# Transformer block with recurrent heads, sparse attention, gated merge and feed-forward

A Trainium2 kernel in Tile, and a series of changes to it. Each change is traced through the code, then its result is given.

The kernel normalises and transposes the input into a high and a low part, `UTH` and `UTL`, and forms each large projection from three partial products with `mm3`. Weights stream through the three-slot "raw" tag, are split by ScalarE and by VectorE or GpSimd, and are consumed in the order in which they were added. In the first main phase `driver` interleaves a dense generator, which makes the tiles of `order_b1`, with a second one that runs the gates and four recurrent heads; the yields of the second set how many dense steps are issued in between. Work left over from one head waits in the list `other` and is taken up one entry per chunk of a later head. Tile derives the waits between engines from tile accesses and from slot reuse, and later phases do the sparse attention, the merge and the feed-forward layer.

## The inputs

The reference program's inputs, by name, type and shape:

~~~text
x: float32 [1, 1024, 1024]
g_norm_mix: float32 [1, 1024]
w_in: float32 [1, 1024, 5408]
b_in: float32 [1, 5408]
b_fgate: float32 [1, 4]
conv_qk: float32 [1, 4, 1024]
g_mlstm_head: float32 [1, 512]
pe_cmp: float32 [1, 2, 32, 64]
w_cmp1: float32 [1, 2, 2048, 128]
w_cmp2: float32 [1, 2, 128, 64]
rel_bias: float32 [32, 8]
w_branch: float32 [1, 2, 512, 1024]
w_out: float32 [1, 1024, 1024]
g_norm_ffn: float32 [1, 1024]
w_gate: float32 [1, 1024, 2816]
w_up: float32 [1, 1024, 2816]
w_down: float32 [1, 2816, 1024]
g_final: float32 [1024]
~~~

## The kernel

This version passes the check below. Parts that the changes do not touch are left out, as marked.

~~~python
from contextlib import ExitStack
import concourse.bass as bass
import concourse.tile as tile
from concourse import mybir
from concourse._compat import with_exitstack
from concourse.masks import make_identity
F32 = mybir.dt.float32
F32R = mybir.dt.float32r
AF = mybir.ActivationFunctionType
ALU = mybir.AluOpType
PSUM = bass.MemoryType.PSUM
P = 128
T = 1024
NT = 8
D = 1024
KT = 8
MH = 4
MD = 128
NH = 8
HD = 64
NCMP = 63
NFF = 22
FFG = (4, 4, 4, 4, 3, 3)
C_MQ, C_MK, C_MV, C_MO, C_MI, C_MF = 0, 512, 1024, 1536, 2048, 2052
C_NQ, C_KV, C_NG, C_MG = 2056, 2568, 3336, 3360
C_KC, C_VC, C_KS, C_VS, C_KW, C_VW = (C_KV + 128 * j for j in range(6))
R_MQ, R_MO, R_NQ, R_KV, R_MG, R_CV, R_GH, R_PE, N_ROW = 0, 12, 16, 20, 26, 42, 74, 78, 110
RW = 1920
FX = 1152
NEG = -1.0e30
EPS = 1.0e-6
MM = 216.0
def cast32(ap):
    return ap.bitcast(F32)
@with_exitstack
def body(ctx, tc, a, out, stop=None, dbg=None):
# ... lines 37 to 40 left out
    con = ctx.enter_context(tc.tile_pool(name="con", bufs=1))
    wpl = ctx.enter_context(tc.tile_pool(name="wpl", bufs=1))
    cst = con.tile([P, 3, P], F32, name="cst")
# ... lines 44 to 46 left out
    eps = con.tile([P, 1], F32, name="eps")
    nc.vector.memset(eps, EPS)
    warm = con.tile([P, 1], F32, name="warm")
    nc.scalar.activation(warm, eps, AF.Sqrt)
    att_stack = ctx.enter_context(ExitStack())
    att = att_stack.enter_context(tc.tile_pool(name="att", bufs=1, side="right"))
    UTH = con.tile([P, KT, T], F32R, name="UTH")
    UTL = con.tile([P, KT, T], F32R, name="UTL")
    GT = att.tile([P, NT, 32], F32, name="GT")
    VHL = att.tile([P, NT, 4, P], F32R, name="VHL")
    VHC = att.tile([64, 2, P], F32R, name="VHC")
    KHC = att.tile([P, 2, 64], F32R, name="KHC")
    KLC = att.tile([64, 2, 64], F32R, name="KLC")
    COLS = con.tile([P, N_ROW], F32, name="COLS")
    NQB = con.tile([P, 4], F32, name="NQB")
    BF = att.tile([P, MH], F32, name="BF")
    GCOL = att.tile([P, 32], F32, name="GCOL")
    ECOL = att.tile([P, 32], F32, name="ECOL")
# ... lines 65 to 76 left out
    class Stream:
        def __init__(self):
            self.jobs = []
            self.raw = {}
            self.res = {}
            self.nd = 0
            self.ns = 0
        def add(self, src, shape, dst):
            self.jobs.append((src, shape, dst))
            return len(self.jobs) - 1
        def dma(self, upto):
            while self.nd <= min(upto, len(self.jobs) - 1):
                src, (n, m), _ = self.jobs[self.nd]
                t = wpl.tile([P, T], F32, name=f"raw{self.nd}", tag="raw", bufs=3)
                v = t[:, 0:n * m].rearrange("p (n m) -> p n m", n=n)
                col = 0
                for s in (src if isinstance(src, list) else [src]):
                    w = s.shape[-1]
                    nc.sync.dma_start(v[:, :, col:col + w], s)
                    col += w
                self.raw[self.nd] = v
                self.nd += 1
        def split(self, upto, pool=False):
            while self.ns <= min(upto, len(self.jobs) - 1):
                n = self.ns
                self.dma(n)
                v = self.raw.pop(n)
                dst = self.jobs[n][2]
                if dst is None:
                    hi = wpl.tile([P, KT, P], F32R, name=f"whi{n}", tag="whi", bufs=2)
                    lo = wpl.tile([P, KT, P], F32R, name=f"wlo{n}", tag="wlo", bufs=2)
                else:
                    hi, lo = dst()
                nc.scalar.activation(hi, v, AF.Copy)
                eng = nc.gpsimd if pool else nc.vector
                eng.tensor_tensor(lo, v, cast32(hi), ALU.subtract)
                self.res[n] = (hi, lo)
                self.ns += 1
        def get(self, n):
            self.split(n)
            return self.res.pop(n)
    ws = Stream()
    def wcols(w, c, n=P):
        return w.rearrange("(k p) c -> p k c", p=P)[:, :, c:c + n]
    big = {}
    def split_evict(hi, lo, src):
        nc.scalar.activation(hi, src, AF.Copy)
        nc.vector.tensor_tensor(lo, src, cast32(hi), ALU.subtract)
    def mm3(ps, ah, al, bh, bl, first, last):
        nc.tensor.matmul(ps, ah, bh, start=first, stop=False)
        nc.tensor.matmul(ps, ah, bl, start=False, stop=False)
        nc.tensor.matmul(ps, al, bh, start=False, stop=last)
    def rstd(st, n):
        nc.vector.tensor_scalar(st[:, 0:1], st[:, 0:1], 1.0 / n, EPS, ALU.mult, ALU.add)
        nc.scalar.activation(st[:, 1:2], st[:, 0:1], AF.Sqrt)
        nc.vector.reciprocal(st[:, 2:3], st[:, 1:2])
        nc.vector.scalar_tensor_tensor(st[:, 3:4], st[:, 2:3], st[:, 0:1], st[:, 2:3], ALU.mult, ALU.mult)
        nc.vector.tensor_scalar(st[:, 3:4], st[:, 3:4], -0.5, 1.5, ALU.mult, ALU.add)
        nc.vector.tensor_tensor(st[:, 2:3], st[:, 2:3], st[:, 3:4], ALU.mult)
    win = a["w_in"]
    j_p0 = []
    for k0, n in ((0, 3), (3, 3), (6, 2)):
        def dst(k0=k0, n=n):
            return big["p0h"][:, k0:k0 + n, :], big["p0l"][:, k0:k0 + n, :]
        wk = win.rearrange("(k p) c -> p k c", p=P)[:, k0:k0 + n, :]
        j_p0.append(ws.add([wk[:, :, C_VS:C_VS + P], wk[:, :, C_VW:C_VW + P + 24], wk[:, :, C_MI:C_MI + 8]], (n, 288), dst))
    j_mv = []
    for k0 in range(0, KT, 2):
        def dst(k0=k0):
            return big["mvh"][:, k0:k0 + 2, :], big["mvl"][:, k0:k0 + 2, :]
        wk = win.rearrange("(k p) c -> p k c", p=P)[:, k0:k0 + 2, :]
        j_mv.append(ws.add(wk[:, :, C_MV:C_MV + 512], (2, 512), dst))
    def wu(ap):
        return ws.add(ap, (KT, P), None)
    j_b1 = {}
    order_b1 = [("q", 0), ("k", 0), ("q", 1), ("k", 1), ("o", 0), ("q", 2), ("k", 2), ("o", 1),
                ("q", 3), ("k", 3), ("o", 2), ("kc", 0), ("kc", 1), ("o", 3)]
    colof = {"q": C_MQ, "k": C_MK, "o": C_MO}
    for nm, j in order_b1:
        c = (C_KC, C_VC)[j] if nm == "kc" else colof[nm] + P * j
        j_b1[nm, j] = wu(wcols(win, c))
    order_b2 = [("ks", 0), ("ks", 1), ("nq", 0), ("nq", 1), ("nq", 2), ("nq", 3)]
    for nm, j in order_b2:
        c = (C_KS, C_KW)[j] if nm == "ks" else C_NQ + P * j
        j_b1[nm, j] = wu(wcols(win, c))
    j_mg = [wu(wcols(win, C_MG + P * j)) for j in range(16)]
    wbr = a["w_branch"].rearrange("n (k p) c -> p (n k) c", p=P)
    j_br = [wu(wbr[:, :, P * d:P * d + P]) for d in range(8)]
    def cost_yield(n):
        return n * MM
    def driver(dense, aux):
        live = True
        for c in aux:
            need = 650.0 if c is None else c
            if c is None and not live:
                raise RuntimeError("second stream starved")
            while need > 0 and live:
                try:
                    need -= next(dense)
                except StopIteration:
                    live = False
        for c in dense:
            pass
    with ExitStack() as sa:
        vpool = sa.enter_context(tc.tile_pool(name="vpool", bufs=1, reuse_waits="tile"))
        MV = vpool.tile([P, NT, MH, MD + 1], F32, name="MV")
        pa = ExitStack()
        ap_ = pa.enter_context(tc.tile_pool(name="stA", bufs=1, reuse_waits="tile"))
        psT = pa.enter_context(tc.tile_pool(name="psT", bufs=1, space=PSUM))
        big["p0h"] = ap_.tile([P, KT, 288], F32R, name="p0h", tag="p0h")
        big["p0l"] = ap_.tile([P, KT, 288], F32R, name="p0l")
        big["mvh"] = ap_.tile([P, KT, 512], F32R, name="mvh")
        big["mvl"] = ap_.tile([P, KT, 512], F32R, name="mvl")
        gB = ap_.tile([P, D], F32, name="gB")
        BB = ap_.tile([P, 288], F32, name="BB")
        BV = ap_.tile([P, 512], F32, name="BV")
        xt = {}
        def load_x(i):
            xt[i] = ap_.tile([P, D], F32, name=f"x{i}", tag="x", bufs=4)
            nc.sync.dma_start(xt[i], a["x"][P * i:P * i + P, :])
        load_x(0)
        nc.sync.dma_start(gB, a["g_norm_mix"].partition_broadcast(P))
        nc.sync.dma_start(cst, a["cst"].rearrange("p (n c) -> p n c", n=3))
        bin_ = a["b_in"]
        ws.dma(j_p0[-1])
        load_x(1)
        load_x(2)
        nc.gpsimd.dma_start(BB[:, 0:128], bin_[C_VS:C_VS + P].partition_broadcast(P))
        nc.gpsimd.dma_start(BB[:, 128:280], bin_[C_VW:C_VW + 152].partition_broadcast(P))
        nc.gpsimd.dma_start(BB[:, 280:288], bin_[C_MI:C_MI + 8].partition_broadcast(P))
        nc.gpsimd.dma_start(BV, bin_[C_MV:C_MV + 512].partition_broadcast(P))
        rows = ap_.tile([N_ROW, P], F32, name="rows")
        rv = lambda v, n: v.rearrange("(n c) -> n c", c=P)
        nc.gpsimd.dma_start(rows[0:16, :], rv(bin_[0:2048], 16))
        nc.gpsimd.dma_start(rows[16:20, :], rv(bin_[C_NQ:C_NQ + 512], 4))
        nc.gpsimd.dma_start(rows[20:26, :], rv(bin_[C_KV:C_KV + 768], 6))
        nc.gpsimd.dma_start(rows[26:42, :], rv(bin_[C_MG:C_MG + 2048], 16))
# ... lines 214 to 219 left out
        def norm(i):
            st = ap_.tile([P, 4], F32, name=f"st{i}", tag="st", bufs=3)
            x_ = xt[i]
            sq = ap_.tile([P, D], mybir.dt.bfloat16, name=f"sq{i}", tag="sq", bufs=1)
            nc.scalar.activation(sq, xt[i], AF.Square, accum_out=st[:, 0:1])
            rstd(st, D)
            nc.vector.scalar_tensor_tensor(x_, xt[i], st[:, 2:3], gB, ALU.mult, ALU.mult)
            xs[i] = x_
            if i + 3 < NT:
                load_x(i + 3)
        def trans(i):
            pt = psT.tile([P, KT, P], F32, name=f"pt{i}", tag="pt", bufs=2)
            for k in range(KT):
                nc.tensor.transpose(pt[:, k, :], xs[i][:, P * k:P * k + P], ident)
            cs = slice(P * i, P * i + P)
            split_evict(UTH[:, :, cs], UTL[:, :, cs], pt)
        def p0(i):
            ps = psT.tile([P, 512], F32, name=f"p0_{i}", tag="D", bufs=3)
            cs = slice(P * i, P * i + P)
            for k in range(KT):
                mm3(ps[:, 0:288], UTH[:, k, cs], UTL[:, k, cs], big["p0h"][:, k, :], big["p0l"][:, k, :], k == 0, k == KT - 1)
            vt = ap_.tile([P, 256], F32, name=f"vt{i}", tag="vt", bufs=2)
            nc.vector.tensor_tensor(vt, ps[:, 0:256], BB[:, 0:256], ALU.add)
            nc.vector.tensor_tensor(GT[:, i, :], ps[:, 256:288], BB[:, 256:288], ALU.add)
            v4 = vt.rearrange("p (n d) -> p n d", n=4)
            split_evict(VHL[:, i, :, 0:64], VHL[:, i, :, 64:128], v4)
        def mv(i):
            ps = psT.tile([P, 512], F32, name=f"mv_{i}", tag="D", bufs=3)
            cs = slice(P * i, P * i + P)
            for k in range(KT):
                mm3(ps, UTH[:, k, cs], UTL[:, k, cs], big["mvh"][:, k, :], big["mvl"][:, k, :], k == 0, k == KT - 1)
            nc.vector.tensor_tensor(MV[:, i, :, 0:MD], ps.rearrange("p (h d) -> p h d", h=MH),
                                    BV.rearrange("p (h d) -> p h d", h=MH), ALU.add)
        norm(0)
        ws.split(j_p0[-1])
        trans(0)
        norm(1)
        for i in range(NT):
            if i + 1 < NT:
                trans(i + 1)
            p0(i)
            if i + 2 < NT:
                norm(i + 2)
            if i == 0:
                ws.split(j_mv[-1])
            else:
                mv(i - 1)
            if i == 3:
                ws.dma(j_b1["q", 1])
            if i == 6:
                ws.split(j_b1["q", 0])
        ws.split(j_b1["k", 0])
        mv(NT - 1)
        pm = psT.tile([P, 512], F32, name="pm", tag="X", bufs=1)
# ... lines 274 to 286 left out
        bp = pb_.enter_context(tc.tile_pool(name="stB", bufs=1, reuse_waits="tile"))
        psB = pb_.enter_context(tc.tile_pool(name="psB", bufs=1, space=PSUM, reuse_waits="tile"))
        qT, kT, sO = {}, {}, {}
        ready = set()
        def fm_tile(n, psp, dtag, dbufs, evict, pool=False, deep=False, mark=False):
            wh, wl = ws.get(n)
            for half in range(2):
                ps = psp.tile([P, 512], F32, name=f"d{n}_{half}", tag=dtag, bufs=dbufs)
# ... lines 295 to 308 left out
        def b_tile(nm, j):
            n = j_b1[nm, j]
            if nm in ("q", "k"):
                tt = j + (4 if nm == "k" else 0)
                pad = bp.tile([P, T + 3], F32, name=f"pad{nm}{j}", tag="pad", bufs=2)
                nc.gpsimd.memset(pad[:, 0:3], 0.0)
                acc = bp.tile([P, T], F32, name=f"{nm}T{j}", tag=nm + "T", bufs=2)
                def evict(ps, half):
                    nc.scalar.activation(pad[:, 3 + 512 * half:515 + 512 * half], ps, AF.Identity,
                                         bias=COLS[:, tt:tt + 1])
                    w = lambda i: COLS[:, R_CV + 8 * i + tt:R_CV + 8 * i + tt + 1]
                    z0 = 512 * half
                    av = acc[:, z0:z0 + 512]
                    nc.vector.tensor_scalar(av, pad[:, z0:z0 + 512], w(0), None, ALU.mult)
                    for i in range(1, 4):
                        nc.vector.scalar_tensor_tensor(av, pad[:, z0 + i:z0 + i + 512], w(i), av, ALU.mult, ALU.add)
                    if nm == "k" and half == 1:
                        nc.scalar.activation(qT[j], qT[j], AF.Silu)
                        nc.scalar.activation(acc, acc, AF.Silu)
                (qT if nm == "q" else kT)[j] = acc
            elif nm == "o":
                so = bp.tile([P, T], F32, name=f"so{j}", tag="so", bufs=1)
                sO[j] = so
                def evict(ps, half):
                    nc.scalar.activation(so[:, 512 * half:512 * half + 512], ps, AF.Identity,
                                         bias=COLS[:, R_MO + j:R_MO + j + 1])
                    if half == 1:
                        nc.scalar.activation(so, so, AF.Sigmoid)
            else:
                def evict(ps, half):
                    st = bp.tile([P, 512], F32, name=f"kcs{j}{half}", tag="kcs", bufs=2)
                    rr = R_KV + j
                    nc.scalar.activation(st, ps, AF.Identity, bias=COLS[:, rr:rr + 1])
                    nc.gpsimd.dma_start(d_kc[j][:, 512 * half:512 * half + 512], st)
            yield from fm_tile(n, psB, "D", 2, evict, pool=True)
            ready.add((nm, j))
        def b_dense():
            for nm, j in order_b1:
                yield from b_tile(nm, j)
        relt = bp.tile([33, NH], F32, name="relt")
        nc.vector.memset(relt, 1.0)
        nc.scalar.dma_start(relt[0:32, :], a["rel_bias"])
        def gates():
            gall = [bp.tile([P, NT, MD + 1], F32, name=f"gall{z}", tag="nd", bufs=2) for z in range(2)]
            used = []
            def t(nm, n=P):
                used.append(nm)
                z = len(used) - 1
                return gall[z // NT][0:32, z % NT, 0:n]
            pg = psB.tile([P, 512], F32, name="pg", tag="Y", bufs=1)
            gif = bp.tile([P, 2, NT, MH], F32, name="gif")
# ... lines 360 to 370 left out
            nc.scalar.preload_act_table_set("natural_log_exp_and_others")
# ... lines 372 to 389 left out
            pr = psB.tile([P, 512], F32, name="pr", tag="Y", bufs=1)
            nc.tensor.transpose(pr[0:1, 0:32], pk[:, 0:1], ident[0:32, 0:32])
            nc.tensor.transpose(pr[0:1, 32:64], pk[:, 1:2], ident[0:32, 0:32])
            rw = bp.tile([1, 64], F32, name="g_rw")
            mp = bp.tile([1, 9, 4], F32, name="g_mp")
# ... lines 395 to 400 left out
            pc = psB.tile([P, 512], F32, name="pc", tag="Y", bufs=1)
# ... lines 402 to 412 left out
            pq = psB.tile([P, 512], F32, name="pq", tag="Y", bufs=1)
# ... lines 414 to 418 left out
            yield 2600.0
        def rel_rows():
            for s in range(4):
                sl = slice(480 * s, 480 * s + 480)
                OH = bp.tile([33, 480], F32, name=f"OH{s}", tag="OH", bufs=2)
                nc.sync.dma_start(OH, a["oh"][:, sl])
                pb = psB.tile([P, 512], F32, name=f"pb{s}", tag="Y", bufs=1)
                nc.tensor.matmul(pb[0:NH, 0:480], relt, OH, start=True, stop=True)
                rrow = bp.tile([NH, 480], F32, name=f"rrow{s}", tag="rrow", bufs=2)
                nc.vector.tensor_copy(rrow, pb[0:NH, 0:480])
                nc.gpsimd.dma_start(d_row[:, sl], rrow)
                yield 2600.0
            for h in range(NH):
                nc.gpsimd.dma_start(d_rep[h], d_row[h, :].partition_broadcast(P))
                yield 650.0
        MBS = {}
        def core_load(h):
            MB = bp.tile([P, NT, P], F32, name=f"MB{h}", tag="MB", bufs=2)
            SB = bp.tile([P, NT, P], F32, name=f"SB{h}", tag="SB", bufs=2)
            for d_, s_ in ((d_M, MB), (d_S, SB)):
                r0 = d_[h:h + 1, :]
                nc.sync.dma_start(s_, bass.AP(tensor=r0.tensor, offset=r0.offset, ap=[[0, P], [4 * P, NT], [1, P]]))
            MBS[h] = MB, SB
        def core(h, other):
            MB, SB = MBS[h]
            while ("k", h) not in ready:
                yield None
            q3 = qT[h].rearrange("p (c t) -> p c t", c=NT)
            k3 = kT[h].rearrange("p (c t) -> p c t", c=NT)
            dec = bp.tile([P, NT], F32, name=f"dec{h}", tag="dec", bufs=2)
# ... lines 449 to 451 left out
            nd = bp.tile([P, NT, MD + 1], F32, name=f"nd{h}", tag="nd", bufs=2)
            ss = bp.tile([P, 4, NT], F32, name=f"ss{h}", tag="ss", bufs=2)
            CN = bp.tile([P, MD + 1], F32, name=f"CN{h}", tag="CN", bufs=2)
            PT, KW = {}, {}
            def st_a(c):
                pa_ = psB.tile([P, 512], F32, name=f"pa{h}_{c}", tag="A", bufs=2)
                nc.tensor.matmul(pa_[:, 0:128], k3[:, c, :], q3[:, c, :], start=True, stop=True)
                nc.tensor.transpose(pa_[:, 128:256], k3[:, c, :], ident)
                E_ = bp.tile([P, P], F32, name=f"E{h}_{c}", tag="E", bufs=2)
                nc.scalar.activation(E_, MB[:, c, :], AF.Exp, bias=GCOL[:, 4 * c + h:4 * c + h + 1])
                PT[c] = bp.tile([P, P], F32, name=f"PT{h}_{c}", tag="PT", bufs=3)
                KW[c] = bp.tile([P, P], F32, name=f"KW{h}_{c}", tag="KW", bufs=3)
                nc.vector.tensor_tensor(PT[c], pa_[:, 0:128], E_, ALU.mult)
                nc.vector.tensor_scalar(KW[c], pa_[:, 128:256], E_[:, 127:128], None, ALU.mult)
            def st_b(c):
                pn = psB.tile([P, 512], F32, name=f"pn{h}_{c}", tag="B", bufs=2)
                v_ = MV[:, c, h, :]
                nc.tensor.matmul(pn[:, 0:MD + 1], PT[c], v_, start=True, stop=(c == 0))
                if c > 0:
                    nc.tensor.matmul(pn[:, 0:MD + 1], SB[:, c, :], CN, start=False, stop=True)
                if c < NT - 1:
                    pu = psB.tile([P, 512], F32, name=f"pu{h}_{c}", tag="C", bufs=1)
                    nc.tensor.matmul(pu[:, 0:MD + 1], KW[c], v_, start=True, stop=True)
                    if c == 0:
                        nc.vector.tensor_copy(CN, pu[:, 0:MD + 1])
# ... lines 477 to 479 left out
            def squares(c):
                j_ = bp.tile([P, P], mybir.dt.bfloat16, name=f"jk{h}{c}", tag="jk", bufs=2)
                nc.scalar.activation(j_, nd[:, c, 0:MD], AF.Square, accum_out=ss[:, 0, c:c + 1])
            yield 3000.0
            for c in range(2):
                st_a(c)
                yield 1300.0
            for c in range(NT):
# ... lines 488 to 492 left out
                yield 2200.0
                if other and other[0][0]():
                    other.pop(0)[1]()
            squares(NT - 1)
            def norm_head():
                den = nd[:, :, MD]
                t0, t1, t2 = ss[:, 1, :], ss[:, 2, :], ss[:, 3, :]
                nc.vector.scalar_tensor_tensor(t0, den, -1.0, den, ALU.mult, ALU.max)
                nc.vector.tensor_tensor(t0, t0, ECOL[:, h:32:4], ALU.max)
                nc.vector.reciprocal(t0, t0)
                nc.vector.tensor_tensor(t1, t0, t0, ALU.mult)
                nc.vector.tensor_tensor(t1, t1, ss[:, 0, :], ALU.mult)
                nc.vector.tensor_scalar(t1, t1, 1.0 / MD, EPS, ALU.mult, ALU.add)
                nc.scalar.activation(t2, t1, AF.Ln)
                nc.scalar.activation(t2, t2, AF.Exp, scale=-0.5)
                ss_ = ss[:, 0, :]
                nc.vector.tensor_tensor(ss_, t2, t2, ALU.mult)
                nc.vector.tensor_tensor(ss_, ss_, t1, ALU.mult)
                nc.vector.tensor_scalar(ss_, ss_, -0.5, 1.5, ALU.mult, ALU.add)
                nc.vector.tensor_tensor(t2, t2, ss_, ALU.mult)
                nc.vector.tensor_tensor(t2, t2, t0, ALU.mult)
            hn = bp.tile([P, NT, MD], F32, name=f"hn{h}", tag="hn", bufs=1)
            ym = bp.tile([P, T], F32, name=f"ym{h}", tag="ym", bufs=1)
            def scale_head():
                nc.vector.tensor_tensor(hn, nd[:, :, 0:MD], ss[:, 3, :, None].to_broadcast([P, NT, MD]), ALU.mult)
            def out_head(half):
                py = psB.tile([P, 512], F32, name=f"py{h}{half}", tag="Y", bufs=1)
                for c in range(4):
                    nc.tensor.transpose(py[:, P * c:P * c + P], hn[:, 4 * half + c, :], ident)
                hs = slice(512 * half, 512 * half + 512)
                nc.vector.scalar_tensor_tensor(ym[:, hs], py, COLS[:, R_GH + h:R_GH + h + 1], sO[h][:, hs], ALU.mult, ALU.mult)
                if half == 1:
                    nc.gpsimd.dma_start(d_ym[h], ym)
            yes = lambda: True
            other.append((yes, norm_head))
            other.append((yes, scale_head))
            ok = lambda: ("o", h) in ready
            other.append((ok, lambda: out_head(0)))
            other.append((ok, lambda: out_head(1)))
        def b_aux():
            rel = rel_rows()
            yes = lambda: True
            other = [(yes, lambda: next(rel)) for z in range(12)]
            yield from gates()
            core_load(0)
            for h in range(MH):
                if h + 1 < MH:
                    core_load(h + 1)
                yield from core(h, other)
            while other:
                if not other[0][0]():
                    yield None
                else:
                    other.pop(0)[1]()
                    yield 2600.0
        driver(b_dense(), b_aux())
# ... lines 549 to 555 left out
    kq = kq_stack.enter_context(tc.tile_pool(name="kq", bufs=1, reuse_waits="tile"))
    KS, QA, FB, FW = {}, {}, {}, {}
    def load_pair(p):
        g = p // 2
        for r in range(2):
            h = 2 * p + r
            q = kq.tile([P, T], F32R, name=f"QA{h}", tag=f"QA{r}", bufs=2)
# ... lines 563 to 565 left out
        if p % 2 == 0:
            for j in range(2):
                kh = kq.tile([P, T], F32R, name=f"KH{g}{j}", tag=f"KH{j}", bufs=1)
                kl = kq.tile([64, T], F32R, name=f"KL{g}{j}", tag=f"KL{j}", bufs=1)
# ... lines 570 to 574 left out
        for r in range(2):
            h = 2 * p + r
            f = kq.tile([P, T], F32, name=f"FB{h}", tag=f"FB{r}", bufs=1)
            w = kq.tile([P, 640], F32, name=f"FW{h}", tag=f"FW{r}", bufs=1)
# ... lines 579 to 582 left out
    with ExitStack() as sb:
        bp = sb.enter_context(tc.tile_pool(name="stB2", bufs=1, reuse_waits="tile"))
        psB = sb.enter_context(tc.tile_pool(name="psB2", bufs=1, space=PSUM, reuse_waits="tile"))
        def b2_dense():
            for nm, j in order_b2:
                n = j_b1[nm, j]
                def evict(ps, half):
                    hs = slice(512 * half, 512 * half + 512)
                    hi = bp.tile([P, 512], F32R, name=f"h{nm}{j}{half}", tag="sh", bufs=2)
                    lo = bp.tile([P, 512], F32R, name=f"l{nm}{j}{half}", tag="sl", bufs=2)
                    if nm == "ks":
                        rr = R_KV + (2, 4)[j]
                        nc.scalar.activation(hi, ps, AF.Identity, bias=COLS[:, rr:rr + 1])
                        nc.vector.scalar_tensor_tensor(lo, ps, COLS[:, rr:rr + 1], cast32(hi), ALU.add, ALU.subtract)
                        dh, dl = d_kh[j], d_kl[j]
                    else:
                        st = bp.tile([P, 512], F32, name=f"s{nm}{j}{half}", tag="st", bufs=2)
                        nc.scalar.activation(st, ps, AF.Identity, bias=NQB[:, j:j + 1], scale=-0.125)
                        nc.vector.tensor_copy(hi, st)
                        nc.vector.tensor_tensor(lo, st, cast32(hi), ALU.subtract)
                        dh, dl = d_qh[j], d_ql[j]
                    nc.gpsimd.dma_start(dh[:, hs], cast32(hi))
                    nc.gpsimd.dma_start(dl[:, hs], cast32(lo))
                yield from fm_tile(n, psB, "D", 2, evict)
                if nm == "nq" and j == 0:
                    load_pair(0)
        def compress():
            w2 = bp.tile([P, 2, P], F32, name="w2")
# ... lines 611 to 615 left out
            for j in range(2):
                KX = bp.tile([P, 2, T], F32, name=f"KX{j}", tag="KX", bufs=1)
                w1 = bp.tile([P, 16, P], F32, name=f"w1{j}", tag="w1", bufs=1)
# ... lines 619 to 624 left out
                fl = bp.tile([P, 16, 2, NCMP], F32, name=f"fl{j}", tag="fl", bufs=1)
# ... lines 626 to 628 left out
                ph = psB.tile([P, 512], F32, name=f"ph{j}", tag="X", bufs=2)
# ... lines 630 to 633 left out
                hs = bp.tile([P, 2 * NCMP], F32, name=f"hs{j}", tag="hs", bufs=2)
                nc.scalar.activation(hs, ph[:, 0:126], AF.Silu)
                yield 1.0
                po = psB.tile([P, 512], F32, name=f"po{j}", tag="X", bufs=2)
                if j == 0:
                    nc.tensor.matmul(po[:, 0:126], w2[:, 0, :], hs, start=True, stop=True)
                    p3 = po[:, 0:126].rearrange("p (g c) -> p g c", g=2)
                    nc.scalar.activation(KHC[:, :, 0:NCMP], p3, AF.Copy)
                    nc.vector.tensor_tensor(KLC[:, :, 0:NCMP], p3[0:64], cast32(KHC)[0:64, :, 0:NCMP], ALU.subtract)
                else:
                    for g in range(2):
                        nc.tensor.matmul(po[0:NCMP, 64 * g:64 * g + 64], hs[:, NCMP * g:NCMP * g + NCMP], w2[:, 1, 0:64], start=True, stop=True)
                    p3 = po[0:NCMP, 0:128].rearrange("p (g d) -> p g d", g=2)
                    nc.scalar.activation(VHC[0:NCMP, :, 0:64], p3, AF.Copy)
# ... lines 648 to 659 left out
    with ExitStack() as sc:
        cp = sc.enter_context(tc.tile_pool(name="stC", bufs=1, reuse_waits="tile"))
        psC = sc.enter_context(tc.tile_pool(name="psC", bufs=1, space=PSUM, reuse_waits="tile"))
        def c_dense():
            for j in range(16):
                def evict(ps, half):
                    hs = slice(512 * half, 512 * half + 512)
                    st = cp.tile([P, 512], F32, name=f"mg{j}{half}", tag="mg", bufs=2)
                    nc.scalar.activation(st, ps, AF.Identity, bias=COLS[:, R_MG + j:R_MG + j + 1])
                    nc.sync.dma_start(d_mg[j][:, hs], st)
                yield from fm_tile(j_mg[j], psC, "D", 1, evict, pool=True, mark=True)
        order = (0, 7, 1, 6, 2, 5, 3, 4)
        units = [(p, i) for p in range(4) for i in order]
        NU = len(units)
        nwin = lambda i: min(i + 1, 5)
        ncmp = lambda i: 8 * i + 7
        SUM, NXT, RS, EX = {}, {}, {}, {}
        fin = {}
        def s_job(u, kind, r):
# ... lines 679 to 681 left out
            if kind == "w" and r == 0:
                NXT[u] = cp.tile([P, 2, 3], F32, name=f"nx{u}", tag="nx", bufs=3)
                SUM[u] = cp.tile([P, 2, 3], F32, name=f"sm{u}", tag="sm", bufs=3)
                RS[u] = cp.tile([P, 2, 3], F32, name=f"rs{u}", tag="rs", bufs=3)
            nx, sm = NXT[u], SUM[u]
            s = psC.tile([P, T], F32, name=f"S{u}{kind}{r}", tag="S", bufs=2)
            if kind == "c":
                n8, nn = 8 * i + 8, ncmp(i)
                e = cp.tile([P, 2, 64], F32, name=f"E{u}c", tag="Ec", bufs=3)
                EX[u, "c"] = e
                for q in range(2):
                    o = s[:, 64 * q:64 * q + n8]
                    nc.tensor.matmul(o, QA[2 * p + q][:, cs], KHC[:, g, 0:n8], start=True, stop=False)
                    nc.tensor.matmul(o, QA[2 * p + q][0:64, cs], KLC[:, g, 0:n8], start=False, stop=True)
                y0 = 31 + 16 * (56 - 8 * i)
                rows_ = [(e[:, q, 0:nn], s[:, 64 * q:64 * q + nn], FB[2 * p + q][:, y0:y0 + 16 * (nn - 1) + 1:16], q, 0)
                         for q in range(2)]
                cost = 4 * 107.0
            else:
# ... lines 701 to 705 left out
                for c0 in range(0, n, 512):
                    m = min(512, n - c0)
                    nc.tensor.matmul(s[:, c0:c0 + m], q_[:, cs], kh[:, k0 + c0:k0 + c0 + m], start=True, stop=False)
                    nc.tensor.matmul(s[:, c0:c0 + m], q_[0:64, cs], kl[:, k0 + c0:k0 + c0 + m], start=False, stop=True)
                    cost += 2 * max(107.0, m / 2.4)
                e = cp.tile([P, T if b == 1 else 640], F32, name=f"E{u}{kind}{r}", tag="E" + kind, bufs=4)
# ... lines 712 to 717 left out
            def low():
                for e_, s_, f_, q, b in rows_:
                    nc.vector.tensor_tensor_reduce(e_, s_, f_, 1.0, 1.0e29, ALU.add, ALU.min, nx[:, q, b:b + 1])
            def exp():
                for e_, s_, f_, q, b in rows_:
                    nc.scalar.activation(e_, e_, AF.Exp, bias=nx[:, q, b:b + 1], scale=-1.0, accum_out=sm[:, q, b:b + 1])
            return cost, low, exp
        def scale(u, part):
# ... lines 726 to 729 left out
            def first():
                nc.vector.tensor_scalar(rs, sm, 1.0e-30, None, ALU.max)
                nc.vector.reciprocal(rs, rs)
                nc.vector.tensor_tensor(rs, rs, gt, ALU.mult)
            def one(b, r):
                n = (ncmp(i), P * (i + 1), P * nwin(i))[b]
                e = EX[u, "c"][:, r, 0:n] if b == 0 else EX[u, "w" if b == 2 else "s", r][:, 0:n]
                nc.vector.tensor_scalar(e, e, RS[u][:, r, b:b + 1], None, ALU.mult)
            todo = [(first, None)]
            for b in ((2, 0) if part == 0 else (1,)):
                for r in range(2):
                    todo.append((lambda b=b, r=r: one(b, r), (u, b) if r == 1 else None))
            return todo
        def t_groups(u):
            p, i = units[u]
            bl = [(2, k) for k in range(nwin(i))]
            gr = [(0, bl[z:z + 2]) for z in range(0, len(bl), 2)] + [(0, [(0, 0)])]
            bl = [(1, k) for k in range(i + 1)]
            gr += [(1, bl[z:z + 2]) for z in range(0, len(bl), 2)]
            return gr
        PO = {}
        def t_job(u, gi, grp, last):
# ... lines 752 to 757 left out
            pt = psC.tile([P, 2, 2 * P], F32, name=f"T{u}_{gi}", tag="T", bufs=2)
# ... lines 759 to 762 left out
            th = cp.tile([P, 2, 2 * P], F32R, name=f"TH{u}_{gi}", tag="TH", bufs=3)
            tl = cp.tile([P, 2, 2 * P], F32R, name=f"TL{u}_{gi}", tag="TL", bufs=3)
            th_, tl_, pt_ = th[0:nr, 0:m], tl[0:nr, 0:m], pt[0:nr, 0:m]
            def high():
                nc.scalar.activation(th_, pt_, AF.Copy)
            def low():
                nc.vector.tensor_tensor(tl_, pt_, cast32(th_), ALU.subtract)
            def pv():
                st = PO[u]
                if st[0] is None:
                    st[0] = psC.tile([P, 512], F32, name=f"po{u}", tag="O", bufs=1)
# ... lines 774 to 782 left out
                if last:
                    os_ = cp.tile([P, 256], F32, name=f"os{u}", tag="os", bufs=2)
                    def out_copy():
                        nc.scalar.activation(os_, po, AF.Copy)
                    def folded():
                        pf = psC.tile([P, 2, 2 * P], F32, name=f"pf{u}", tag="T", bufs=2)
                        for r in range(2):
                            nc.tensor.matmul(pf[64 * r:64 * r + 64, 0, 0:P], fold, os_[:, P * r:P * r + P], start=True, stop=True)
                        ys = cp.tile([P, P], F32, name=f"ys{u}", tag="ys", bufs=2)
                        def out_y():
                            nc.vector.tensor_copy(ys, pf[:, 0, 0:P])
                            nc.sync.dma_start(d_yn[p][:, P * i:P * i + P], ys)
                        return out_y
# ... lines 796 to 798 left out
        def c_aux():
# ... lines 800 to 812 left out
            hold = 0
            while si < len(sj) or ti < len(tj) or pvs or folds or outy or lows or exps or scales or small:
                c = 0.0
                run_pv = pvs and (pvs[0][0] <= slot - 2)
                run_fold = folds and folds[0][0] <= slot - 2
                if run_fold:
                    oy = folds.pop(0)[1]()
                    outy.append(oy)
                    c += 428.0
                fin_ = None
                if run_pv:
                    _, pv, m = pvs.pop(0)
                    fin_ = pv()
                    c += 4 * 107.0 * m / 2
# ... lines 827 to 851 left out
                if exps:
                    e_, sc_ = exps.pop(0)
                    e_()
                    if sc_:
                        scales.append((slot, sc_))
                if fin_:
                    fin_[0]()
# ... lines 859 to 920 left out
    with ExitStack() as sd:
        wop = sd.enter_context(tc.tile_pool(name="wop", bufs=1, reuse_waits="tile"))
        wod = {}
        def wo_dst(hf, k0):
            def dst():
                if hf not in wod:
                    wod[hf] = (wop.tile([P, KT, 512], F32R, name=f"woh{hf}", tag="woh", bufs=1),
                               wop.tile([P, KT, 512], F32R, name=f"wol{hf}", tag="wol", bufs=1))
                h_, l_ = wod[hf]
                return h_[:, k0:k0 + 2, :], l_[:, k0:k0 + 2, :]
            return dst
# ... lines 932 to 936 left out
        def dw_dst(t):
            def dst():
                dwt[t] = (fpool[0].tile([P, 1, D], F32R, name=f"dwh{t}", tag="dwh", bufs=4),
                          fpool[0].tile([P, 1, D], F32R, name=f"dwl{t}", tag="dwl", bufs=4))
                return dwt[t]
            return dst
# ... lines 943 to 952 left out
        with ExitStack() as se:
            dp = se.enter_context(tc.tile_pool(name="stD", bufs=1, reuse_waits="tile"))
            psD = se.enter_context(tc.tile_pool(name="psD", bufs=1, space=PSUM, reuse_waits="tile"))
            YH = dp.tile([P, 8, T], F32R, name="YH")
            YL = dp.tile([P, 8, T], F32R, name="YL")
            for b, dy in enumerate((d_ym, d_yn)):
                for k in range(4):
                    for half in range(2):
                        hs = slice(512 * half, 512 * half + 512)
                        y = dp.tile([P, 512], F32, name=f"y{b}{k}{half}", tag="y", bufs=3)
                        nc.gpsimd.dma_start(y, dy[k][:, hs])
                        split_evict(YH[:, 4 * b + k, hs], YL[:, 4 * b + k, hs], y)
            for d in range(8):
                n = j_br[d]
                wh, wl = ws.get(n)
                for half in range(2):
                    hs = slice(512 * half, 512 * half + 512)
                    sg = []
                    for b in range(2):
                        gg = dp.tile([P, 512], F32, name=f"g{d}{half}{b}", tag="g", bufs=4)
# ... lines 973 to 975 left out
                    for b in range(2):
                        ps = psD.tile([P, 512], F32, name=f"br{d}{half}{b}", tag="D", bufs=6)
# ... lines 978 to 990 left out
        hp = tail.enter_context(tc.tile_pool(name="hp", bufs=1, side="right", reuse_waits="tile"))
        H = hp.tile([P, NT, D], F32, name="H")
        with ExitStack() as se:
            ep = se.enter_context(tc.tile_pool(name="stE", bufs=1, reuse_waits="tile"))
            psE = se.enter_context(tc.tile_pool(name="psE", bufs=1, space=PSUM, reuse_waits="tile"))
            gF = ep.tile([P, D], F32, name="gF")
            nc.gpsimd.dma_start(gF, a["g_norm_ffn"].partition_broadcast(P))
            fs = {}
            def normf(i):
                st = ep.tile([P, 4], F32, name=f"fst{i}", tag="st", bufs=3)
                sq = ep.tile([P, D], F32, name=f"fsq{i}", tag="sq", bufs=1)
                nc.scalar.activation(sq, H[:, i, :], AF.Square, accum_out=st[:, 0:1])
                rstd(st, D)
                f = ep.tile([P, D], F32, name=f"f{i}", tag="f", bufs=2)
                nc.vector.scalar_tensor_tensor(f, H[:, i, :], st[:, 2:3], gF, ALU.mult, ALU.mult)
                fs[i] = f
            def transf(i):
                pt = psE.tile([P, KT, P], F32, name=f"fpt{i}", tag="pt", bufs=2)
                for k in range(KT):
                    nc.tensor.transpose(pt[:, k, :], fs[i][:, P * k:P * k + P], ident)
                cs = slice(P * i, P * i + P)
                split_evict(UTH[:, :, cs], UTL[:, :, cs], pt)
            for hf in range(2):
# ... lines 1014 to 1017 left out
                for i in range(NT):
                    xr = ep.tile([P, 512], F32, name=f"xr{hf}{i}", tag="xr", bufs=3)
                    nc.gpsimd.dma_start(xr, a["x"][P * i:P * i + P, ds_])
                    cs = slice(P * i, P * i + P)
                    ps = psE.tile([P, 512], F32, name=f"wo{hf}{i}", tag="D", bufs=4)
# ... lines 1023 to 1034 left out
    with ExitStack() as sf:
        fp = sf.enter_context(tc.tile_pool(name="stF", bufs=1, reuse_waits="tile"))
        psF = sf.enter_context(tc.tile_pool(name="psF", bufs=1, space=PSUM, reuse_waits="tile"))
        fpool.append(fp)
        gL = fp.tile([P, D], F32, name="gL")
        nc.gpsimd.dma_start(gL, a["g_final"].partition_broadcast(P))
        for t0, G in plan:
            AH, AL = {}, {}
            last_grp = t0 + G == NFF
            for t in range(t0, t0 + G):
                AH[t] = fp.tile([P, T], F32R, name=f"AH{t}", tag="AH", bufs=4)
                AL[t] = fp.tile([P, T], F32R, name=f"AL{t}", tag="AL", bufs=4)
                sil = {}
                def ev_g(ps, half, t=t):
                    s = fp.tile([P, 512], F32, name=f"sil{t}{half}", tag="sil", bufs=2)
                    nc.scalar.activation(s, ps, AF.Silu)
                    sil[half] = s
                def ev_u(ps, half, t=t):
                    hs = slice(512 * half, 512 * half + 512)
                    s = sil[half]
                    nc.vector.tensor_tensor(s, ps, s, ALU.mult)
                    split_evict(AH[t][:, hs], AL[t][:, hs], s)
# ... lines 1057 to 1060 left out
            for i in range(NT):
                cs = slice(P * i, P * i + P)
                for hf in range(2):
                    ds_ = slice(512 * hf, 512 * hf + 512)
                    ps = psF.tile([P, 512], F32, name=f"dn{t0}{i}{hf}", tag="D", bufs=6)
# ... lines 1066 to 1069 left out
                if last_grp:
                    st = fp.tile([P, 4], F32, name=f"lst{i}", tag="st", bufs=3)
                    o = fp.tile([P, D], F32, name=f"o{i}", tag="o", bufs=2)
# ... lines 1073 to 1076 left out
_SHAPES = {
# ... lines 1078 to 1104 left out
def kernel(**inputs):
# ... lines 1106 to 1112 left out
    for k, v in data.items():
        arrays[f"in_{k}"] = v
        aps[k] = nc.dram_tensor(f"in_{k}", v.shape, mybir.dt.from_np(v.dtype), kind="ExternalInput").ap()
    out = nc.dram_tensor("out_0", (T, D), F32, kind="ExternalOutput").ap()
# ... lines 1117 to 1121 left out
~~~

## The check

Each version is built for the chip and then run in the instruction-level simulator with its race detector on. The run must end, and the outputs must be finite and agree with the reference within bounds. A version can fail by a data race (a PSUM bank conflict among them), a semaphore race, a deadlock, NaN or inf, wrong values, a read of memory that it has not written, or a refusal by the build. The simulator fills memory that was never written with NaN and refuses most reads of bytes that still belong to an earlier tile. Tile gives a tile its slot at its first write; tiles of one tag take their slots in the order in which the code first writes them, while other ready work may be reordered; a deadlock over slots is found when the kernel is built.

## Change 1, to the kernel above

~~~diff
--- before.py
+++ after.py
@@ -30,6 +30,7 @@
 NEG = -1.0e30
 EPS = 1.0e-6
 MM = 216.0
+EXPLN = "natural_log_exp_and_others"
 def cast32(ap):
     return ap.bitcast(F32)
 @with_exitstack
@@ -198,8 +199,8 @@
         nc.sync.dma_start(gB, a["g_norm_mix"].partition_broadcast(P))
         nc.sync.dma_start(cst, a["cst"].rearrange("p (n c) -> p n c", n=3))
         bin_ = a["b_in"]
+        load_x(1)
         ws.dma(j_p0[-1])
-        load_x(1)
         load_x(2)
         nc.gpsimd.dma_start(BB[:, 0:128], bin_[C_VS:C_VS + P].partition_broadcast(P))
         nc.gpsimd.dma_start(BB[:, 128:280], bin_[C_VW:C_VW + 152].partition_broadcast(P))
@@ -251,15 +252,15 @@
             nc.vector.tensor_tensor(MV[:, i, :, 0:MD], ps.rearrange("p (h d) -> p h d", h=MH),
                                     BV.rearrange("p (h d) -> p h d", h=MH), ALU.add)
         norm(0)
+        norm(1)
+        trans(0)
         ws.split(j_p0[-1])
-        trans(0)
-        norm(1)
         for i in range(NT):
             if i + 1 < NT:
                 trans(i + 1)
-            p0(i)
             if i + 2 < NT:
                 norm(i + 2)
+            p0(i)
             if i == 0:
                 ws.split(j_mv[-1])
             else:
@@ -325,6 +326,7 @@
                     if nm == "k" and half == 1:
                         nc.scalar.activation(qT[j], qT[j], AF.Silu)
                         nc.scalar.activation(acc, acc, AF.Silu)
+                        nc.scalar.preload_act_table_set(EXPLN)
                 (qT if nm == "q" else kT)[j] = acc
             elif nm == "o":
                 so = bp.tile([P, T], F32, name=f"so{j}", tag="so", bufs=1)
@@ -368,7 +370,7 @@
             ab, e, u, ln, r, lf, bc, g = (t(n) for n in ("ab", "e", "u", "ln", "r", "lf", "bc", "g"))
             zero = t("z")
             nc.vector.memset(zero, 0.0)
-            nc.scalar.preload_act_table_set("natural_log_exp_and_others")
+            nc.scalar.preload_act_table_set(EXPLN)
             nc.scalar.activation(ab, fT, AF.Abs)
             nc.scalar.activation(e, ab, AF.Exp, scale=-1.0)
             yield 2600.0
@@ -416,6 +418,7 @@
             nc.vector.tensor_copy(GCOL, pq[:, 0:32])
             nc.vector.tensor_scalar(ECOL, pq[:, 32:64], float(MD ** 0.5), None, ALU.mult)
             nc.scalar.activation(GT[:, :, 0:24], GT[:, :, 0:24], AF.Sigmoid)
+            nc.scalar.preload_act_table_set(EXPLN)
             yield 2600.0
         def rel_rows():
             for s in range(4):
~~~

The change issues the `x1` load before the first weight DMAs, moves `norm` and `trans` ahead of the `p0` work, and preloads the `EXPLN` table set at three points. Two things are to be checked: whether `x4`, loaded by `norm(1)`, takes its "x" slot only after `trans(0)` has read `x0`, and whether every activation after a preload runs with a table set that contains its function.

The "x" tag has `bufs=4`. Slots go to x0, x1, x2, then to x3 from `norm(0)` and x4 from `norm(1)`. The load of x4 now precedes `trans(0)` in the code, and its slot is the one that x0 holds. `trans(0)` reads x0, scaled in place by `norm(0)`, and `ident`, and writes `UTH` and `UTL`. It needs nothing from x4 or from a load queued behind it, so TensorE reads x0, the slot comes free and x4 lands. In the loop `trans(i + 1)` stands before `norm(i + 2)`, whose load takes the slot of exactly that x tile. `ws.split(j_p0[-1])` still precedes `p0(0)`.

`EXPLN` names the set that holds both exp and ln. `AF.Silu` or `AF.Sigmoid` may follow a preload, but the Trainium skill's ScalarE page says that a back-end pass puts a load before every activation that needs one. A preload touches no tile and yields nothing to `driver`, so it can cost a table switch but cannot change a value or the pace.

Verdict: it passes the check.

Result: the version passed the check.

## Change 2, on top of change 1

~~~diff
--- before.py
+++ after.py
@@ -336,6 +336,7 @@
                                          bias=COLS[:, R_MO + j:R_MO + j + 1])
                     if half == 1:
                         nc.scalar.activation(so, so, AF.Sigmoid)
+                        nc.scalar.preload_act_table_set(EXPLN)
             else:
                 def evict(ps, half):
                     st = bp.tile([P, 512], F32, name=f"kcs{j}{half}", tag="kcs", bufs=2)
@@ -435,6 +436,7 @@
                 nc.gpsimd.dma_start(d_rep[h], d_row[h, :].partition_broadcast(P))
                 yield 650.0
         MBS = {}
+        spare = []
         def core_load(h):
             MB = bp.tile([P, NT, P], F32, name=f"MB{h}", tag="MB", bufs=2)
             SB = bp.tile([P, NT, P], F32, name=f"SB{h}", tag="SB", bufs=2)
@@ -496,6 +498,8 @@
                 yield 2200.0
                 if other and other[0][0]():
                     other.pop(0)[1]()
+                elif spare:
+                    spare.pop(0)()
             squares(NT - 1)
             def norm_head():
                 den = nd[:, :, MD]
@@ -508,6 +512,8 @@
                 nc.vector.tensor_scalar(t1, t1, 1.0 / MD, EPS, ALU.mult, ALU.add)
                 nc.scalar.activation(t2, t1, AF.Ln)
                 nc.scalar.activation(t2, t2, AF.Exp, scale=-0.5)
+            def norm_two():
+                t0, t1, t2 = ss[:, 1, :], ss[:, 2, :], ss[:, 3, :]
                 ss_ = ss[:, 0, :]
                 nc.vector.tensor_tensor(ss_, t2, t2, ALU.mult)
                 nc.vector.tensor_tensor(ss_, ss_, t1, ALU.mult)
@@ -528,20 +534,23 @@
                     nc.gpsimd.dma_start(d_ym[h], ym)
             yes = lambda: True
             other.append((yes, norm_head))
+            other.append((yes, norm_two))
             other.append((yes, scale_head))
             ok = lambda: ("o", h) in ready
             other.append((ok, lambda: out_head(0)))
             other.append((ok, lambda: out_head(1)))
         def b_aux():
             rel = rel_rows()
-            yes = lambda: True
-            other = [(yes, lambda: next(rel)) for z in range(12)]
+            other = []
+            spare.extend([lambda: next(rel)] * 12)
             yield from gates()
             core_load(0)
             for h in range(MH):
                 if h + 1 < MH:
                     core_load(h + 1)
                 yield from core(h, other)
+            while spare:
+                spare.pop(0)()
             while other:
                 if not other[0][0]():
                     yield None
~~~

The change moves the twelve `rel_rows` steps from `other` to a `spare` list, splits `norm_head` with `norm_two`, and preloads `EXPLN` after the `so` sigmoid. Two things are to be checked: whether each `so` slot is released by `out_head` without waiting on work behind the next `so` write, and whether all `rel_rows` steps are issued before anything reads `d_rep`.

`core` offers one turn per chunk, eight per head. In the version it starts from, twelve `rel_rows` entries stand ahead of head 0, so its fourth entry, `out_head(1)`, falls on turn 16, the last of `core(1)`. Now `other` is empty throughout `core(0)`, whose eight turns go to `spare`. Head 0's five entries take the first five turns of `core(1)`, so the last read of `so0` comes on turn 13. No yield changed, so that is three turns earlier against the same projections. Heads 1 and 2 are read out by turn 5 of the next `core`. Between `("o", 1)` and `("o", 2)` lie two whole projections, and `("o", 3)` ends `order_b1`, with nothing behind it that wants its "D" slots.

`rel_rows` yields 4 + 8 = 12 times, matching the twelve `next(rel)`. Eight run in `core(0)`, three on turns 6 to 8 of `core(1)`, one in `core(2)`, and `while spare:` would empty any rest. `load_pair(0)` is called from `b2_dense`, after `driver` has returned, so `d_rep` is complete in program order.

Verdict: it passes the check.

Result: the version passed the check.

## Change 3, on top of change 2

~~~diff
--- before.py
+++ after.py
@@ -512,8 +512,6 @@
                 nc.vector.tensor_scalar(t1, t1, 1.0 / MD, EPS, ALU.mult, ALU.add)
                 nc.scalar.activation(t2, t1, AF.Ln)
                 nc.scalar.activation(t2, t2, AF.Exp, scale=-0.5)
-            def norm_two():
-                t0, t1, t2 = ss[:, 1, :], ss[:, 2, :], ss[:, 3, :]
                 ss_ = ss[:, 0, :]
                 nc.vector.tensor_tensor(ss_, t2, t2, ALU.mult)
                 nc.vector.tensor_tensor(ss_, ss_, t1, ALU.mult)
@@ -534,7 +532,6 @@
                     nc.gpsimd.dma_start(d_ym[h], ym)
             yes = lambda: True
             other.append((yes, norm_head))
-            other.append((yes, norm_two))
             other.append((yes, scale_head))
             ok = lambda: ("o", h) in ready
             other.append((ok, lambda: out_head(0)))
~~~

The change folds `norm_two` back into `norm_head`, so each head again adds four entries to `other`, while `spare` and the table preloads stay. Two things are to be checked: whether the merged `norm_head` leaves the final scale in `ss[:, 3, :]` before `scale_head` reads it, and whether the new pace of `other` lets `out_head` release each `so` before the next one blocks.

The merged `norm_head` reads `nd` and `ECOL` and writes one tile, `ss`. `t0`, `t1` and `t2` are rows 1, 2 and 3. Row 0, the sum of squares, is read into `t1` before `ss_ = ss[:, 0, :]` reuses it as scratch. The last line, `nc.vector.tensor_tensor(t2, t2, t0, ALU.mult)`, leaves the scale in row 3. `scale_head` is the next entry of `other` and reads `ss[:, 3, :, None]`, so Tile sees a read after a write on the same tile and orders the two.

Each head now adds four entries. `core(0)` spends its eight turns on `spare`. `core(1)` takes `norm_head`, `scale_head` and the two `out_head` calls on turns 1 to 4, so the last read of `so0` is issued on turn 12 instead of 13. Heads 1 and 2 likewise finish on turn 4 of the following `core` instead of turn 5. The yields that pace the projections are the same, so `so0`, `so1` and `so2` are each read one turn sooner than in the version it starts from, and no later tile waits for the slot of `so3`. Turns 5 to 8 of `core(1)` take the remaining four `spare` steps: 8 + 4 = 12.

Verdict: it passes the check.

Result: the version passed the check.

## Change 4, on top of change 2

~~~diff
--- before.py
+++ after.py
@@ -326,7 +326,6 @@
                     if nm == "k" and half == 1:
                         nc.scalar.activation(qT[j], qT[j], AF.Silu)
                         nc.scalar.activation(acc, acc, AF.Silu)
-                        nc.scalar.preload_act_table_set(EXPLN)
                 (qT if nm == "q" else kT)[j] = acc
             elif nm == "o":
                 so = bp.tile([P, T], F32, name=f"so{j}", tag="so", bufs=1)
@@ -336,7 +335,6 @@
                                          bias=COLS[:, R_MO + j:R_MO + j + 1])
                     if half == 1:
                         nc.scalar.activation(so, so, AF.Sigmoid)
-                        nc.scalar.preload_act_table_set(EXPLN)
             else:
                 def evict(ps, half):
                     st = bp.tile([P, 512], F32, name=f"kcs{j}{half}", tag="kcs", bufs=2)
~~~

The change removes the `EXPLN` preloads after the `Silu` pair and after the `so` sigmoid, keeping those in `gates`. Two things are to be checked: whether each `Exp` and `Ln` in `st_a` and `norm_head` still runs with a table set that holds it, and whether the instruction order left without the preloads still lets every "so" and "pad" slot be released.

`st_a` runs `AF.Exp`, and `norm_head` runs `AF.Ln` and `AF.Exp`, while `b_tile` puts `AF.Silu` and `AF.Sigmoid` between them on ScalarE. Without the two preloads, a set loaded for one of those can be active when an `Exp` comes up. The Trainium skill's ScalarE page states that a back-end pass places a load before every activation that needs one. The `Exp` or `Ln` therefore still reads its own table, and a switch costs about 2.7 µs and no correctness.

A preload names no tile and yields nothing, so removing it moves no entry of `other`. Head 0's five entries still take turns 1 to 5 of `core(1)`, after eight `spare` steps in `core(0)`, so `so0` is last read on turn 13 as in the version it starts from. Each "pad" tile is written by one memset and two `AF.Identity` evictions. Its only readers are the `tensor_scalar` and three `scalar_tensor_tensor` lines per half of the same `b_tile`. Those lines write `acc`, whose "qT" and "kT" tags have two slots each, so for j = 2 and 3 they also wait until `core(j - 2)` has read its `qT` and `kT`. A preload has no part in that wait, so the wait is the same as in the version it starts from.

Verdict: it passes the check.

Result: the version passed the check.

## Change 5, to the kernel above

~~~diff
--- before.py
+++ after.py
@@ -20,7 +20,7 @@
 HD = 64
 NCMP = 63
 NFF = 22
-FFG = (4, 4, 4, 4, 3, 3)
+FFG = (3, 3, 4, 4, 4, 4)
 C_MQ, C_MK, C_MV, C_MO, C_MI, C_MF = 0, 512, 1024, 1536, 2048, 2052
 C_NQ, C_KV, C_NG, C_MG = 2056, 2568, 3336, 3360
 C_KC, C_VC, C_KS, C_VS, C_KW, C_VW = (C_KV + 128 * j for j in range(6))
@@ -30,6 +30,7 @@
 NEG = -1.0e30
 EPS = 1.0e-6
 MM = 216.0
+EXPLN = "natural_log_exp_and_others"
 def cast32(ap):
     return ap.bitcast(F32)
 @with_exitstack
@@ -150,15 +151,14 @@
         return ws.add(ap, (KT, P), None)
     j_b1 = {}
     order_b1 = [("q", 0), ("k", 0), ("q", 1), ("k", 1), ("o", 0), ("q", 2), ("k", 2), ("o", 1),
-                ("q", 3), ("k", 3), ("o", 2), ("kc", 0), ("kc", 1), ("o", 3)]
+                ("q", 3), ("k", 3), ("o", 2), ("kc", 0), ("kc", 1), ("ks", 0), ("o", 3), ("ks", 1)]
     colof = {"q": C_MQ, "k": C_MK, "o": C_MO}
     for nm, j in order_b1:
-        c = (C_KC, C_VC)[j] if nm == "kc" else colof[nm] + P * j
+        c = {"kc": (C_KC, C_VC), "ks": (C_KS, C_KW)}[nm][j] if nm in ("kc", "ks") else colof[nm] + P * j
         j_b1[nm, j] = wu(wcols(win, c))
-    order_b2 = [("ks", 0), ("ks", 1), ("nq", 0), ("nq", 1), ("nq", 2), ("nq", 3)]
+    order_b2 = [("nq", 0), ("nq", 1), ("nq", 2), ("nq", 3)]
     for nm, j in order_b2:
-        c = (C_KS, C_KW)[j] if nm == "ks" else C_NQ + P * j
-        j_b1[nm, j] = wu(wcols(win, c))
+        j_b1[nm, j] = wu(wcols(win, C_NQ + P * j))
     j_mg = [wu(wcols(win, C_MG + P * j)) for j in range(16)]
     wbr = a["w_branch"].rearrange("n (k p) c -> p (n k) c", p=P)
     j_br = [wu(wbr[:, :, P * d:P * d + P]) for d in range(8)]
~~~

The change reorders `FFG`, moves the "ks" projections from `order_b2` into `order_b1`, and puts ("o", 3) between them. Two things are to be checked: whether `b_tile` sends the "ks" tiles, with their own biases and high and low parts, to the `d_kh` and `d_kl` that later loads read, and whether the "AH", "AL" and "dwh" buffers suit the new group order.

`b_tile` has three branches: `if nm in ("q", "k"):`, `elif nm == "o":` and a plain `else`. ("ks", 0) and ("ks", 1) fall into the last. There the bias row is `rr = R_KV + j`, 20 or 21, and one fp32 tile goes to `d_kc[j]`; no high and low parts are formed. The rows for "ks" are `R_KV + (2, 4)[j]`, 22 and 24, and they stand in `b2_dense` together with `dh, dl = d_kh[j], d_kl[j]`. That branch needs `nm == "ks"`, but `order_b2` now holds only "nq", so it never runs. `d_kh` and `d_kl` are never written, and the later loads take in NaN.

The new group order is harmless: 3 + 3 + 4 * 4 = 22 = `NFF`, and no group exceeds the four buffers of "AH", "AL" and "dwh". A second fault is that the "ks" evictions overwrite `d_kc[0]` and `d_kc[1]`. Those values are wrong but finite and need a comparison to be noticed, whereas the unwritten `d_kh` is NaN as soon as it is read.

Verdict: it produces NaN or inf.

Result: the version produced NaN or inf.

~~~text
NonfiniteError: d_kh0_98 has 65536 nan elements, 100%
~~~

## Change 6, on top of change 1

~~~diff
--- before.py
+++ after.py
@@ -336,6 +336,7 @@
                                          bias=COLS[:, R_MO + j:R_MO + j + 1])
                     if half == 1:
                         nc.scalar.activation(so, so, AF.Sigmoid)
+                        nc.scalar.preload_act_table_set(EXPLN)
             else:
                 def evict(ps, half):
                     st = bp.tile([P, 512], F32, name=f"kcs{j}{half}", tag="kcs", bufs=2)
@@ -508,6 +509,8 @@
                 nc.vector.tensor_scalar(t1, t1, 1.0 / MD, EPS, ALU.mult, ALU.add)
                 nc.scalar.activation(t2, t1, AF.Ln)
                 nc.scalar.activation(t2, t2, AF.Exp, scale=-0.5)
+            def norm_two():
+                t0, t1, t2 = ss[:, 1, :], ss[:, 2, :], ss[:, 3, :]
                 ss_ = ss[:, 0, :]
                 nc.vector.tensor_tensor(ss_, t2, t2, ALU.mult)
                 nc.vector.tensor_tensor(ss_, ss_, t1, ALU.mult)
@@ -528,6 +531,7 @@
                     nc.gpsimd.dma_start(d_ym[h], ym)
             yes = lambda: True
             other.append((yes, norm_head))
+            other.append((yes, norm_two))
             other.append((yes, scale_head))
             ok = lambda: ("o", h) in ready
             other.append((ok, lambda: out_head(0)))
~~~

The change preloads `EXPLN` after the `so` sigmoid and moves the second half of `norm_head` into `norm_two`, a separate entry in `other`. Two things are to be checked: whether `out_head`, now one entry later behind the `rel_rows` steps, can release each `so` slot without depending on work blocked by the next `so`, and whether `norm_two` finds `norm_head`'s values intact in `ss`.

`other` starts with twelve `rel_rows` entries and loses one per chunk. Head 0 adds five, so its `out_head(1)` is entry 17, and `core(0)` and `core(1)` have 16 turns. `driver` rounds every yield up to whole dense steps of at least one `mm3`, 648 ns, since `mm3` has no yield inside; a projection takes 16 of them, eight per half. A `core` costs 5 + 3 + 3 + 8 * 4 = 43 steps. `core(0)` needs `("k", 0)`, step 32, so turn 17 comes no earlier than 32 + 86 + 15 = 133. `("o", 1)` ends at 128; by then `("q", 3)` has begun.

`so1` needs the single "so" slot, which `so0` keeps until `out_head(1)` reads it. The write blocks ScalarE and the splits behind it, so the three "raw" slots fill. Both halves of `("o", 1)` keep the two "D" slots. The first matmul of `("q", 3)` waits for one, and `body` runs under `tc.manual_schedule()`, so the transposes of `out_head(1)` stay behind it. The circle is closed.

`norm_two` is sound: it reads rows of head 0's own `ss`, right after `norm_head`.

Verdict: it deadlocks.

Result: the version deadlocked.

~~~text
DeadlockException: Deadlock detected!
Tile so1_1728 (needed by I-1774, InstActivation from kernel.py::335) is waiting for a slot of tag 'so' of pool 'stB' (bufs=1); all of that tag's slots are held by so0_1314.
Tile raw19_2143 (needed by I-2144, InstDMACopy from kernel.py::96) is waiting for a slot of tag 'raw' of pool 'wpl' (bufs=3); all of that tag's slots are held by raw16_1733, raw17_1838, raw18_1991.
Tile d15_0_1834 (needed by I-1835, InstMatmult from kernel.py::127) is waiting for a slot of tag 'D' of pool 'psB' (bufs=2); all of that tag's slots are held by d14_0_1729, d14_1_1782.
If the tiles on a line above must be live at the same time, raise bufs= for their tag or give some of them another tag.
  line 1124, in kernel: with tile.TileContext(nc) as tc:
~~~

## Change 7, to the kernel above

~~~diff
--- before.py
+++ after.py
@@ -432,6 +432,7 @@
                 nc.gpsimd.dma_start(d_rep[h], d_row[h, :].partition_broadcast(P))
                 yield 650.0
         MBS = {}
+        spare = []
         def core_load(h):
             MB = bp.tile([P, NT, P], F32, name=f"MB{h}", tag="MB", bufs=2)
             SB = bp.tile([P, NT, P], F32, name=f"SB{h}", tag="SB", bufs=2)
@@ -493,6 +494,8 @@
                 yield 2200.0
                 if other and other[0][0]():
                     other.pop(0)[1]()
+                elif spare:
+                    spare.pop(0)()
             squares(NT - 1)
             def norm_head():
                 den = nd[:, :, MD]
@@ -505,6 +508,8 @@
                 nc.vector.tensor_scalar(t1, t1, 1.0 / MD, EPS, ALU.mult, ALU.add)
                 nc.scalar.activation(t2, t1, AF.Ln)
                 nc.scalar.activation(t2, t2, AF.Exp, scale=-0.5)
+            def norm_two():
+                t0, t1, t2 = ss[:, 1, :], ss[:, 2, :], ss[:, 3, :]
                 ss_ = ss[:, 0, :]
                 nc.vector.tensor_tensor(ss_, t2, t2, ALU.mult)
                 nc.vector.tensor_tensor(ss_, ss_, t1, ALU.mult)
@@ -525,6 +530,7 @@
                     nc.gpsimd.dma_start(d_ym[h], ym)
             yes = lambda: True
             other.append((yes, norm_head))
+            other.append((yes, norm_two))
             other.append((yes, scale_head))
             ok = lambda: ("o", h) in ready
             other.append((ok, lambda: out_head(0)))
~~~

The change adds an empty `spare` list with a fallback pop in `core`, and moves the end of `norm_head` into `norm_two`, a fifth `other` entry per head. Two things are to be checked: whether `norm_two` finishes `ss[:, 3, :]` before `scale_head` reads it, and whether `out_head`, one entry later, can release each `so` slot without waiting on work behind the next `so` write.

`norm_two` works on the same `ss` rows as `norm_head` and ends by writing `t2`, row 3. `scale_head` is appended after it and reads `ss[:, 3, :, None]`, so the tile access orders them. `spare` is never filled, so its `elif` does nothing.

Twelve `rel_rows` entries precede head 0's five, which makes `out_head(1)` entry 17. `core(0)` and `core(1)` offer 16 turns, so it waits for the first chunk of `core(2)`. In dense steps of at least one `mm3`, 648 ns, rounded up by `driver`, a `core` takes 43, and `core(0)` starts after 32. Turn 17 is at 32 + 86 + 5 + 3 + 3 + 4 = 133 or later. `("o", 1)` occupies steps 113 to 128, then `("q", 3)` follows.

So `so1` is to be written while `so0` holds the only "so" slot. The unevicted halves of `("o", 1)` hold both "D" slots, and the first matmul of `("q", 3)` waits on TensorE. Behind it stand the transposes of `out_head(1)`, without which `so0` is never read and released. ScalarE's splits stop as well, and "raw" fills.

Verdict: it deadlocks.

Result: the version deadlocked.

~~~text
DeadlockException: Deadlock detected!
Tile so1_1723 (needed by I-1769, InstActivation from kernel.py::333) is waiting for a slot of tag 'so' of pool 'stB' (bufs=1); all of that tag's slots are held by so0_1311.
Tile raw19_2136 (needed by I-2137, InstDMACopy from kernel.py::95) is waiting for a slot of tag 'raw' of pool 'wpl' (bufs=3); all of that tag's slots are held by raw16_1728, raw17_1832, raw18_1985.
Tile d15_0_1828 (needed by I-1829, InstMatmult from kernel.py::126) is waiting for a slot of tag 'D' of pool 'psB' (bufs=2); all of that tag's slots are held by d14_0_1724, d14_1_1777.
If the tiles on a line above must be live at the same time, raise bufs= for their tag or give some of them another tag.
  line 1123, in kernel: with tile.TileContext(nc) as tc:
~~~
